# A change to a kernel

A Trainium2 kernel in raw Bass. Each change is traced through the code before it is run; then its result is given, and at the end why.

## The inputs

From the reference program:

~~~python
D_MODEL = 1024
BATCH = 1
SEQ = 256
DEPTH = 2
DA_HEADS = 4
DA_HEAD_DIM = 64
DA_WIDTH = DA_HEADS * 2 * DA_HEAD_DIM
CONV_CH = 512
CONV_WIDTH = 31
SB_HEADS = 8
SB_HEAD_DIM = 64
SB_WIDTH = SB_HEADS * SB_HEAD_DIM
N_BRANCH = 3
Q_BLOCK = 128
ROPE_THETA = 10000.0
MAX_POS_OFFSET = 1024
EPS = 1e-6
NEG_INF = -1e30
IN_SIZES = (DA_WIDTH, DA_WIDTH, DA_WIDTH, 2 * CONV_CH, SB_WIDTH, SB_WIDTH, SB_WIDTH, N_BRANCH * D_MODEL)
IN_COLS = sum(IN_SIZES)
IN_SPLITS = tuple(int(v) for v in np.cumsum(IN_SIZES)[:-1])
N_EXPERTS = 64
TOP_K = 8
N_GROUPS = 8
TOPK_GROUPS = 4
EXPERT_FF = 256
SHARED_FF = 256
ROUTED_SCALE = 2.5
EXPERT_BLOCK = 128
CTX_LEN = 256
GRID_W = 64
N_EVEN = (DEPTH + 1) // 2
N_ODD = DEPTH // 2
M_HEADS = 4
M_HEAD_DIM = D_MODEL // M_HEADS
M_WIDTH = M_HEADS * M_HEAD_DIM
M_CHUNK = 128
M_CONV = 3
P_WINDOWS = (2, 4, 8, 16)
P_GROUPS = len(P_WINDOWS)
P_GROUP_DIM = D_MODEL // P_GROUPS
P_WIDTH = P_GROUPS * P_GROUP_DIM
AB_WIDTH = M_WIDTH + P_WIDTH
def setup_inputs(seed=0):
    out = dict(first_inputs(seed))
    for name, value in second_inputs(seed + 1).items():
        if name != "x":
            out[name + "_2"] = value
    return out
def setup_inputs(seed=0):
    import zlib
    import numpy as np
    out = dict(_drawn_inputs(seed))
    spreads = {}
    factors = {'norm_mix_g': 4.078,
     'qn_g': 5.141,
     'kn_g': 6.735,
     'lam_q1': 4.167,
     'lam_k1': 6.063,
     'subln_g': 4.576,
     'b_dw': 5.315,
     'conv_ln_g': 6.273,
     'conv_ln_b': 8.0,
     'b_proj_b': 5.381,
     'g_pre_2': 3.778,
     'g_post_2': 7.163,
     'ab_mnorm_2': 22.421,
     'ab_pool_scale_2': 8.0,
     'c_sink_2': 64.0,
     'lam_q2': 2.858}
    for name, (base, spread) in spreads.items():
        noise = np.random.default_rng([zlib.crc32(name.encode()), seed]).standard_normal(out[name].shape)
        drawn = base * np.exp(spread * noise) if base else spread * noise
        out[name] = __import__('jax').numpy.asarray(drawn.astype(out[name].dtype))
    for name, factor in factors.items():
        out[name] = (out[name] * factor).astype(out[name].dtype)
    return out
~~~

## The kernel

This version passes the check below. Parts that the changes do not touch are left out, as marked.

~~~python
import math
from contextlib import ExitStack
import numpy as np
import concourse.bass as bass
from concourse import mybir
F32 = mybir.dt.float32
I32 = mybir.dt.int32
U32 = mybir.dt.uint32
ALU = mybir.AluOpType
ACT = mybir.ActivationFunctionType
AX = mybir.AxisListType.X
P = 128
D = 1024
NEG = -1.0e30
EPS = 1e-6
UNIT = 2048
# ... lines 17 to 20 left out
MORE = 36
# ... lines 22 to 34 left out
HEADS = (slice(0, 64), slice(64, P))
BOTH = (slice(0, SLOTS), slice(SLOTS, P))
LAM_INIT = [0.8 - 0.6 * math.exp(-0.3 * l) for l in range(LAYERS)]
PAUSE = "pause"
def room_for(r):
    return 2 * SLOTS if FIXED <= r < FIXED + ALONE else SLOTS if r < NARROW else SLOTS // 2
def passes():
    out, at = [], {1: FIXED, 2: FIXED + ALONE, 4: NARROW}
    for p, n in enumerate(ORDER):
        first = 2 * p
        if first >= FIXED:
            first = at[n]
# ... lines 47 to 52 left out
PASS = passes()
CONST_COLS = {}
def make_consts():
    p = np.arange(P)
    cols = []
    at = [0]
# ... lines 59 to 66 left out
    half = np.zeros((P, P))
# ... lines 68 to 83 left out
    before = np.where(p[:, None] < p[None, :], 0.0, NEG)
# ... lines 85 to 121 left out
        self.sem, self.name, self.table, self.ps, self.n = sem, name, table, ps, 0
# ... lines 123 to 130 left out
    def also(self, *key):
        assert key not in self.table, key
        self.table[key] = (self.sem, self.n)
    def all(self):
        return self.sem, self.n
class Kit:
    def __init__(self, nc, ctx, I, consts, out):
        self.nc, self.ctx, self.I, self.consts, self.out = nc, ctx, I, consts, out
        self.te, self.ac, self.ve, self.gp, self.sp = nc.tensor, nc.scalar, nc.vector, nc.gpsimd, nc.sync
        self.ev, self.ps = {}, {}
# ... lines 141 to 155 left out
        self.items, self.flat = [], {}
    def sem(self, name):
        return self.ctx.enter_context(self.nc.semaphore(name))
    def sb(self, name, shape):
        return self.ctx.enter_context(self.nc.sbuf_tensor(name, shape, F32))
    def bank(self, *until, only=None):
        if only is None:
            only = self.rot[self.turn % len(self.rot)]
            self.turn += 1
        for key in self.until[only]:
            sem, value = yield key
            if self.te_seen.get(sem.name, 0) < value:
                self.te.wait_ge(sem, value)
                self.te_seen[sem.name] = value
        self.until[only] = until
        return self.banks[only]
    def plan(self, key, units, parts, place=None):
# ... lines 173 to 185 left out
def run(K, programs, lasting=()):
# ... lines 187 to 194 left out
def step(stream):
    got = None
    while True:
        try:
            key = stream.send(got)
        except StopIteration:
            return False
        if key == PAUSE:
            return True
        got = yield key
def pause(n):
    for _ in range(n):
        yield PAUSE
def meet(K, eng, own, name, wait=True):
    K.ev[("end", name, own.name)] = own.all()
    if wait:
        for other in ("pe", "act", "dve", "pool"):
            sem, value = yield ("end", name, other)
            if value > 0 and not (other == "pe" and own.name == "pe"):
                eng.wait_ge(sem, value)
def products(te, o, pairs, first=True, last=True, lax=False):
    for i, (l, r) in enumerate(pairs):
        ins = te.matmul(o, l, r, start=(first and i == 0), stop=(last and i == len(pairs) - 1), skip_group_check=lax)
    return ins
class Arena:
    def __init__(self, K, at=0):
        self.K, self.at = K, at
# ... lines 222 to 231 left out
def memory(K):
    nc, ctx = K.nc, K.ctx
    late = CONST_COLS["band"][0]
    K.cst = K.sb("cst", [P, late + 2048])
    K.cst_place = K.cst[:, late:late + 2048]
    K.ring_t = K.sb("ring", [P, UNITS * UNIT])
    K.x_halves = K.sb("xT", [P, 2, 8, 256])
    K.xT = K.x_halves[:, 1]
    K.hT = K.sb("hT", [P, 4096])
    K.par = K.sb("par", [P, 938])
    K.by_rank = [K.sb("by_rank", [P, EXPERTS])[:, :].bitcast(I32)] * LAYERS
    K.ar = K.sb("ar", [P, AR_COLS])
    K.banks = [ctx.enter_context(nc.psum_tensor(f"ps{i}", [P, 512], F32)) for i in range(8)]
    K.wdw = [K.sb(f"wdw{l}", [P, 124]) for l in range(LAYERS)]
# ... lines 246 to 251 stand in the diff
    K.h = K.hT[:, 0:2048].rearrange("p (k t) -> p k t", k=8)
    K.merged = K.hT[:, 2048:4096].rearrange("p (k t) -> p k t", k=8)
    K.ident, K.ones = C(K, "ident"), C(K, "ones")
    at = [0]
    def col(n):
# ... lines 257 to 260 left out
    K.craw = col(24).rearrange("p (c k) -> p c k", c=3)
    K.cact = col(24).rearrange("p (c k) -> p c k", c=3)
    K.bmod = [col(48).rearrange("p (j k) -> p j k", j=6) for _ in range(LAYERS)]
    K.bmod2 = [col(24).rearrange("p (j k) -> p j k", j=3) for _ in range(2)]
    K.gmix, K.gffn, K.gpre, K.gpost = [[col(8) for _ in range(2)] for _ in range(4)]
    K.brow = [col(64) for _ in range(LAYERS)]
    K.bgate, K.sink = col(4), col(16)
    K.mods = [col(48).rearrange("p (c j k) -> p c j k", c=1, j=6) for _ in range(LAYERS)]
    K.mods2 = [col(48).rearrange("p (c j k) -> p c j k", c=2, j=3) for _ in range(2)]
    K.neglam, K.sublnS = [[col(1) for _ in range(LAYERS)] for _ in range(2)]
    K.lams, K.lexp = col(4), col(4)
    K.amix, K.affn = [[col(8) for _ in range(LAYERS)] for _ in range(2)]
    K.sc2, K.gt2 = [[col(16).rearrange("p (s k) -> p s k", s=2) for _ in range(2)] for _ in range(2)]
    K.e_x, K.t_x = [[col(MORE)] * LAYERS for _ in range(2)]
    K.e_int = [col(1).bitcast(I32) for _ in range(LAYERS)]
    K.n_int = [col(1).bitcast(I32) for _ in range(LAYERS)]
    K.ctx_st = col(4)
# ... lines 278 to 280 left out
def k_major(flat, n, k=8):
    return flat[:, 0:k * n].rearrange("p (k n) -> p k n", k=k)
def places(l):
# ... lines 284 to 286 left out
    for p, of in enumerate(PASS):
# ... lines 288 to 293 left out
        for name, free in (("up", up), ("down", down)):
            for r, _ in of:
                place = min(free, key=lambda k: free[k][0])
                assert free[place][0] < p
                out[name, r] = place, free[place][1]
                free[place] = p, (name, r)
                if place[0] == "consts":
                    out["consts"] = name, r
    return out
def ring_plan(K):
    I = K.I
# ... lines 305 to 313 stand in the diff
    def rows(key, w, k, units):
        src = w.rearrange("(c p) n -> p c n", c=k)
        K.plan(key, units, [(lambda f: k_major(f, src.shape[2], k), src)])
    def shared(l):
        K.plan(("up", l, EXPERTS), 2, [(lambda f: f[:, 0:UNIT], I["ws1"][l].rearrange("(p k) f -> p (k f)", k=8)),
                                       (lambda f: f[:, UNIT:2 * UNIT], I["ws3"][l].rearrange("(p k) f -> p (k f)", k=8))])
        K.plan(("down", l, EXPERTS), 1, [(lambda f: k_major(f, D, 2), I["ws2"][l].rearrange("(j p) n -> p j n", j=2))])
    def views(name, kind, u):
        if kind == "wide":
            return K.wbuf[u][0].rearrange("p m n -> p (m n)") if name == "up" else K.wbuf[u][1]
# ... lines 324 to 330 stand in the diff
            if l == 1 and p == CTX_AT - 1:
                K.plan(("ctx",), 1, [(lambda f: f.rearrange("p (i d) -> p i d", i=2), I["ctx_2"][0].rearrange(
                    "(i p) d -> p i d", p=P))], (K.hT[:, 0:2048], [("used", "down", 1, where["ctx"][1])]))
            for name in ("up", "down"):
                for r, _ in of:
                    (kind, u), before = where[name, r]
                    if name == "up":
                        parts = [(lambda f: f[:, 0:UNIT], ("w1", 8)), (lambda f: f[:, UNIT:2 * UNIT], ("w3", 8))]
                    else:
                        parts = [(lambda f: f[:, 0:UNIT], ("w2", 2))]
# ... lines 341 to 347 stand in the diff
            cols((name, l, j, q), I["w_mod" if name == "mod" else "w_mod_2"][l], j * D + q * 512, 512, 2)
    for j in (1, 0):
        mod("mod", 0, j)
    for l in range(LAYERS):
        for key in early_at(l, "norm"):
            mod(*key)
        for b, after in ((1, ("va", "ua")), (2, ("ug", "qc")), (0, (None, "qk")), (3, (None, "vc"))):
            for q in range(2):
# ... lines 356 to 369 stand in the diff
        shared(l)
        experts(l)
    abw = I["ab_w_in_2"][0]
    cols(("gates",), abw, 7 * D, 16, 1)
    rows(("poolw",), I["ab_pool_w_2"][0].rearrange("g c d -> (g c) d"), 8, 1)
    for g in range(4):
        cols(("pin", g), abw, 5 * D + g * 256, 256, 1)
# ... lines 377 to 389 left out
    K.loads = []
# ... lines 391 to 394 left out
        K.flat[key] = K.ring_t[:, pos * UNIT:(pos + units) * UNIT]
        K.loads.append((key, [("used", *x[2]) for x in under], [(dst(K.flat[key]), src) for dst, src in parts]))
        return pos + units
    for key, units, parts, place in K.items:
# ... lines 399 to 413 left out
def sp_program(K):
# ... lines 415 to 417 left out
    sp.dma_start(K.bmod[0], K.I["b_mod"][0].rearrange("(j p k) -> p j k", j=6, k=8)).then_inc(K.s_part, 16)
    sp.dma_start(K.gmix[0], by_feature(K.I["norm_mix_g"][0])).then_inc(K.s_part, 16)
    counts, expert = [0] * len(landed), {}
    for n, (key, under, parts) in enumerate(K.loads):
# ... lines 422 to 438 left out
def start_memory(K):
    arena = Arena(K, 10360)
    K.rows, K.lamrow, K.posi = arena(3, P), arena(8, 64), arena(256)
    K.posf, K.ang, K.rn, K.wrap = [arena(256) for _ in range(4)]
    K.rt0 = arena(2, 1024)
    K.xin = K.hT[:, 0:2048].rearrange("p (i d) -> p i d", i=2)
    I = K.I
    K.misc, at = [], 0
    K.misc_rows = []
    def row(key, src):
# ... lines 449 to 465 left out
    K.n_rows = at
    K.PM = {k: K.pmisc[:, o:o + n] for k, o, n in K.misc}
def act_params(K):
    ac, I = K.ac, K.I
# ... lines 470 to 473 left out
def pool_params(K):
    I = K.I
    K.gp.wait_ge(*(yield ("ring", "mod", 0, 1, 1)))
    def load(dst, src, slow=False):
        K.gp.dma_start(dst, src, allow_slow_non_contiguous=slow).then_inc(K.s_par, 16)
# ... lines 479 to 502 left out
def late_consts(K):
    late = CONST_COLS["band"][0]
    K.gp.wait_ge(*(yield ("used", *K.where[1]["consts"][:1], 1, K.where[1]["consts"][1])))
    K.gp.dma_start(K.cst[:, late:K.consts.shape[1]], K.consts[:, late:]).then_inc(K.s_late, 16)
def pe_mod_rows(K, name, l, j, col, only=None):
    te = K.te
    for q in range(2):
        w = k_major(K.flat[name, l, j, q], 512)
        b = yield from K.bank(("mod_row", name, l, j, q), only=only)
        te.wait_ge(*(yield ("ring", name, l, j, q)))
        for s in range(2):
            for t in range(4):
                ins = te.matmul(b[32 * t:32 * t + 32, :], col(2 * t + s), w[:, 2 * t + s, :], start=(s == 0),
                                stop=(s == 1))
        ins.then_inc(*K.pe("mod_ps", name, l, j, q, ps=b))
        K.pe.also("used", name, l, j, q)
        yield PAUSE
def first_cond(K):
    return lambda kk: K.cact[:, 0, kk:kk + 1].to_broadcast([P, 32])
def pe_mod_first(K, j):
    te, rows = K.te, pe_mod_rows(K, "mod", 0, j, first_cond(K))
    while (yield from step(rows)):
        pass
    for n in range(2):
        b = yield from K.bank(("mod", "mod", 0, j))
        if n == 0:
            te.wait_ge(*(yield ("mod_row", "mod", 0, j, 1)))
        for k in range(4):
# ... lines 531 to 553 stand in the diff
    for key in early_at(l, place):
# ... lines 555 to 567 stand in the diff
            K.ac.wait_ge(*(yield ("mod_kept", *parts[n - 2])))
        K.ac.activation(K.rt1[n % 2][:, q * 512:(q + 1) * 512], K.ps[("mod_ps", *parts[n], q)][:, :],
# ... lines 570 to 579 stand in the diff
            gp.wait_ge(*(yield ("mod_col", *parts[n - 4])))
        gp.dma_start(kept[0:r, :], K.rt1[n % 2][0::P // r, :]).then_inc(K.s_kept, 16)
        K.n_kept += 16
        K.ev["mod_kept", *key] = (K.s_kept, K.n_kept)
        gp.wait_ge(*K.ev["mod_kept", *key])
        gp.dma_start(col[:, 0:r, :], kept[0:r, :].rearrange("r (p k) -> p r k", k=8)).then_inc(K.s_col, 16)
        K.ev["mod_col", *key] = (K.s_col, K.n_kept)
def dve_mod_sum(K, dst, src, bias, key):
    ve = K.ve
    ve.tensor_reduce(dst, src, AX, ALU.add).then_inc(*K.dve())
    ve.wait_ge(*K.dve.all())
# ... lines 591 to 604 stand in the diff
            b = yield from K.bank(("xT0", c0, i, k0))
            for k in range(k0, k0 + 4):
                ins = K.te.transpose(b[:, (k - k0) * P:(k - k0 + 1) * P], src[:, i, k::8], K.ident)
            ins.then_inc(*K.pe("x_turned", c0, i, k0, ps=b))
def act_turned_in(K, c0):
    for i in range(2):
        for k0 in (0, 4):
            K.ac.wait_ge(*(yield ("x_turned", c0, i, k0)))
            K.ac.activation(K.x_halves[:, c0 // 256, k0:k0 + 4, i * P:(i + 1) * P],
                            K.ps["x_turned", c0, i, k0][:, :].rearrange("p (k t) -> p k t", k=4),
                            ACT.Copy).then_inc(*K.act("xT0", c0, i, k0))
def act_mod_first(K, j):
    for q in range(2):
        K.ac.wait_ge(*(yield ("mod_ps", "mod", 0, j, q)))
        dst = K.rt0[:, j, :].rearrange("p (k f) -> p f k", k=8)[:, q * 64:(q + 1) * 64, :]
        K.ac.activation(dst, K.ps["mod_ps", "mod", 0, j, q][:, :].rearrange("p (f k) -> p f k", k=8),
                        ACT.Copy).then_inc(*K.act("mod_row", "mod", 0, j, q))
def pe_start(K):
    te = K.te
# ... lines 624 to 627 left out
    te.wait_ge(*(yield ("cact",)))
    yield from pe_mod_first(K, 1)
    yield from pe_mod_first(K, 0)
def act_start(K):
    ac = K.ac
    ac.wait_ge(K.s_c, 48)
    ac.activation(K.cact, K.craw, ACT.Silu).then_inc(*K.act("cact"))
# ... lines 635 to 640 left out
def dve_mod_first(K, j):
    part = K.mods[0][:, 0, j, :]
    for n in range(2):
        K.ve.wait_ge(*(yield ("mod_turned", j, n)))
        src = K.ps["mod_turned", j, n][:, :].rearrange("p (k g r) -> p k g r", k=4, g=4)[:, :, :, 0]
        K.ve.tensor_reduce(part[:, 4 * n:4 * n + 4], src, AX, ALU.add).then_inc(*K.dve())
    K.ve.wait_ge(*K.dve.all())
    K.ve.tensor_tensor(part, part, K.bmod[0][:, j, :], ALU.add).then_inc(*K.dve("mod", "mod", 0, j))
# ... lines 649 to 652 left out
    te = K.te
# ... lines 654 to 662 left out
    ac = K.ac
# ... lines 664 to 671 left out
def dve_tables(K):
    ve, own = K.ve, K.dve.all
# ... lines 674 to 679 left out
    two_pi, magic, half = 2.0 * math.pi, 1.5 * 2.0 ** 23, 3.1415925
# ... lines 681 to 701 left out
    ve.tensor_scalar(rn, rn, half, -half, ALU.min, ALU.max).then_inc(*K.dve("cos_arg"))
    for l in range(LAYERS):
        for q in range(2):
            row = K.lamrow[:, 4 * l + 2 * q, :]
            ve.tensor_tensor(row, row, K.lamrow[:, 4 * l + 2 * q + 1, :], ALU.mult).then_inc(*K.dve())
            ve.wait_ge(*own())
            ve.tensor_reduce(K.lams[:, 2 * l + q:2 * l + q + 1], row, AX, ALU.add).then_inc(*K.dve())
# ... lines 709 to 716 left out
def act_norm_sum(K, tag, c0, n, sq, r, before, table=True):
    ac = K.ac
# ... lines 719 to 722 left out
        for key in before(k):
# ... lines 724 to 726 left out
    ac.activation(r, K.ps["norm_sum", tag][:, 0:n], ACT.Ln, bias=C(K, "eps"), scale=1.0 / D).then_inc(*K.act())
    ac.wait_ge(*K.act.all())
    ac.activation(r, r, ACT.Exp, scale=-0.5).then_inc(*K.act("rstd", tag))
# ... lines 730 to 736 left out
def act_norm(K, tag, c0, n, h, shift, sq, r, before, table=True):
# ... lines 738 to 744 left out
        ins = K.te.matmul(b[:, 0:n], K.ones, sq[:, k, :], start=(k == 0), stop=(k == 7))
    ins.then_inc(*K.pe("norm_sum", tag, ps=b))
def dve_norm(K, tag, c0, n, h, scale, r):
    ve = K.ve
# ... lines 749 to 755 left out
def dve_scale(K, dst, part, gain):
    K.ve.scalar_tensor_tensor(dst, part, 1.0, gain, ALU.add, ALU.mult).then_inc(*K.dve())
def layer_memory(K):
    arena = Arena(K)
    K.sq8, K.r1 = arena(8, 256), arena(256)
    arena = Arena(K)
    K.qR, K.kR = arena(4, 256), arena(4, 256)
    K.va, K.vc = arena(2, 512), arena(2, 512)
    K.hpad, K.acc = arena(4, 286), arena(4, 256)
    K.qc, K.kc = K.merged[:, 0:4, :], K.merged[:, 4:8, :]
    keep = arena.at
    K.q_raw, K.q_sq, K.q_t1, K.q_r = [[arena(2, 256) for _ in range(2)] for _ in range(4)]
    arena = Arena(K, keep)
    K.oa, K.oc = arena(4, 256), arena(4, 256)
    K.diff = [dict(s=arena(2, 256), a=arena(256), st=arena(8), at=arena(3, P), o=arena(256)) for _ in range(2)]
    K.stick_z, K.stick_e = [[arena(384) for _ in range(2)] for _ in range(2)]
    K.lnm, K.lnr = arena(256), arena(256)
    K.gate_b = arena(8, 256)
# ... lines 774 to 781 stand in the diff
    K.f_y, K.sg = [arena(256) for _ in range(3)], arena(8, 256)
def mix_ready(K, l):
    return (lambda k: ()) if l == 0 else (lambda k: (("res", l - 1, k), ("res", l - 1, k + 1)))
def in_halves(K, l, b):
    return [k_major(K.flat["in", l, b, q], 512) for q in range(2)]
def pe_pair(te, b, w, h, c0):
    for c in range(2):
        ins = products(te, b[:, c * 256:(c + 1) * 256],
                       [(w[:, kk, c0 + c * P:c0 + (c + 1) * P], h[:, kk, :]) for kk in range(8)])
    return ins
def pe_projections(K, l):
    te, h = K.te, K.h
# ... lines 794 to 801 left out
        for kk in range(8):
# ... lines 803 to 830 left out
    for it in range(4):
# ... lines 832 to 856 left out
    te = K.te
# ... lines 858 to 862 left out
def act_projections(K, l):
    ac = K.ac
# ... lines 865 to 898 left out
    for it in range(4):
        gain = K.PM["qn_g" if it < 2 else "kn_g", l]
        ac.wait_ge(*(yield ("q_ps", l, it)))
        ps = K.ps["q_ps", l, it][:, :].rearrange("p (c t) -> p c t", c=2)
# ... lines 903 to 907 left out
        ac.activation(K.q_raw[it % 2], ps, ACT.Copy, scale=gain).then_inc(*K.act("q_raw", l, it))
# ... lines 909 to 913 left out
    for pr in range(2):
        ac.wait_ge(*(yield ("kc_ps", l, pr)))
        ac.activation(K.kc[:, 2 * pr:2 * pr + 2, :], K.ps["kc_ps", l, pr][:, :].rearrange("p (c t) -> p c t", c=2),
                      ACT.Copy).then_inc(*K.act("kc", l, pr))
    for i in range(2):
        ac.wait_ge(*(yield ("vc_ps", l, i)))
        ac.activation(K.vc[:, i, :], K.ps["vc_ps", l, i][:, :], ACT.Copy).then_inc(*K.act("vc", l, i))
    yield from act_mod_early(K, l, "vc")
def dve_conv(K, l, n0, n1):
    ve = K.ve
    for n in range(n0, n1):
# ... lines 925 to 929 left out
        else:
            ve.wait_ge(*K.ev["conv", l, n - 4])
# ... lines 932 to 934 left out
def dve_projections(K, l):
    ve, own = K.ve, K.dve.all
# ... lines 937 to 950 left out
    at = 0
# ... lines 952 to 956 left out
    for it in range(4):
# ... lines 958 to 974 left out
        at += 9
# ... lines 976 to 982 stand in the diff
    gp.memset(K.hpad[:, :, 0:30], 0.0).then_inc(*K.pool("pad_zero", l))
    yield from pool_mods(K, l, 0, BEFORE_ROPE[l])
    cos = K.cosT[:, :].unsqueeze(1).to_broadcast([P, 2, 256])
    for it in range(4):
# ... lines 987 to 989 left out
def pe_diff(K, l, heads, banks):
    te, M, n = K.te, K.diff[heads[0]], 0
    for hd in heads:
        for i in range(2):
            w = (i + 1) * P
            for mp in range(2):
                b = yield from K.bank(("d_s", l, hd, i, mp), only=banks[n % 2])
                n += 1
                rows = slice(mp * 64, mp * 64 + 64)
# ... lines 999 to 1018 left out
        te.matmul(b[:, 0:256], K.ones, M["o"], start=True, stop=True).then_inc(*K.pe("d_ss", l, hd, ps=b))
        yield from pause(2)
def act_diff(K, l, heads):
    ac, M = K.ac, K.diff[heads[0]]
    s, st, at = M["s"], M["st"], M["at"]
    for hd in heads:
        for i in range(2):
# ... lines 1026 to 1033 left out
            ac.activation(at[:, i:2 * i + 1, :], K.ps["d_turned", l, hd, i][:, 0:w].rearrange("p (k t) -> p k t", k=i + 1),
                          ACT.Copy).then_inc(*K.act("d_at", l, hd, i))
# ... lines 1036 to 1048 left out
def dve_diff(K, l, heads):
    ve, own, M = K.ve, K.dve.all, K.diff[heads[0]]
    s, st, a = M["s"], M["st"], M["a"]
    mask = C(K, "causal")
    for hd in heads:
        for i in range(2):
            w = (i + 1) * P
            yield PAUSE
            for mp in range(2):
                ve.wait_ge(*(yield ("d_qk", l, hd, i, mp)))
                if mp == 0:
                    ve.wait_ge(*own())
                ve.scalar_tensor_tensor(s[:, mp, 0:w], K.ps["d_qk", l, hd, i, mp][:, 0:w], 0.125, mask[:, 256 - w:256],
                                        ALU.mult, ALU.add).then_inc(*K.dve("d_s", l, hd, i, mp))
            ve.wait_ge(*own())
            ve.tensor_reduce(st[:, 0:2], s[:, :, 0:w], AX, ALU.max).then_inc(*K.dve())
            ve.wait_ge(*own())
            ve.tensor_scalar(st[:, 2:4], st[:, 0:2], -1.0, None, ALU.mult).then_inc(*K.dve("d_neg", l, hd, i))
            yield from pause(2)
            ve.wait_ge(*(yield ("d_exp", l, hd, i, 1)))
            ve.reciprocal(st[:, 6:8], st[:, 4:6]).then_inc(*K.dve())
            ve.wait_ge(*own())
            if i == 1 or hd != heads[0]:
                ve.wait_ge(*(yield ("d_turned", l, *((hd, 0) if i == 1 else (heads[0], 1)))))
            ve.tensor_scalar(a[:, 0:w], s[:, 0, 0:w], st[:, 6:7], None, ALU.mult).then_inc(*K.dve())
            ve.tensor_tensor(st[:, 7:8], st[:, 7:8], K.neglam[l], ALU.mult).then_inc(*K.dve())
            ve.wait_ge(*own())
            ve.scalar_tensor_tensor(a[:, 0:w], s[:, 1, 0:w], st[:, 7:8], a[:, 0:w], ALU.mult,
                                    ALU.add).then_inc(*K.dve("d_a", l, hd, i))
            yield from pause(3)
        yield from pause(4)
        ve.wait_ge(*(yield ("d_rstd", l, hd)))
        ve.scalar_tensor_tensor(K.oa[:, hd, :], K.ps["d_pv", l, hd][:, 0:256], K.sublnS[l], M["a"], ALU.mult,
                                ALU.mult).then_inc(*K.dve("d_oa", l, hd))
def pe_stick(K, l, own_bank, banks):
    te, z, e = K.te, K.stick_z, K.stick_e
    for c in range(4):
        for u in range(2):
# ... lines 1087 to 1089 left out
            rows = slice(u * 64, u * 64 + 64)
# ... lines 1091 to 1113 left out
    ac, z, e = K.ac, K.stick_z, K.stick_e
# ... lines 1115 to 1134 left out
def dve_stick(K, l):
    ve, z, e = K.ve, K.stick_z, K.stick_e
    for c in range(4):
        yield PAUSE
        for u in range(2):
            ve.wait_ge(*(yield ("s_qk", l, c, u)))
            if c > 0:
                ve.wait_ge(*(yield ("s_a", l, c - 1, u)))
            ve.scalar_tensor_tensor(z[u], K.ps["s_qk", l, c, u][:, 0:384], 0.125, C(K, "before"), ALU.mult,
                                    ALU.add).then_inc(*K.dve("s_z", l, c, u))
        yield from pause(2)
        for u in range(2):
            ve.wait_ge(*(yield ("s_ln", l, c, u)))
            ve.scalar_tensor_tensor(e[u], z[u], 0.0, e[u], ALU.max, ALU.add).then_inc(*K.dve("s_l", l, c, u))
        yield from pause(2)
        for u in range(2):
            ve.wait_ge(*(yield ("s_sum", l, c, u)))
            ve.tensor_tensor(z[u], z[u], K.ps["s_sum", l, c, u][:, 0:384],
                             ALU.subtract).then_inc(*K.dve("s_log", l, c, u))
        yield from pause(3)
def pe_conv(K, l, bank):
# ... lines 1156 to 1158 left out
    products(K.te, b[:, 0:256], [(K.ones, K.acc[:, c, :]) for c in range(4)]).then_inc(*K.pe("c_sum", l, ps=b))
# ... lines 1160 to 1162 left out
    products(K.te, b[:, 0:256], [(K.ones, K.ob[:, c, :]) for c in range(4)]).then_inc(*K.pe("c_ss", l, ps=b))
    yield from pause(3)
def act_conv(K, l):
    ac = K.ac
    yield from pause(10)
    ac.wait_ge(*(yield ("c_sum", l)))
    ac.activation(K.lnm, K.ps["c_sum", l][:, 0:256], ACT.Copy, scale=1.0 / 512).then_inc(*K.act("c_mean", l))
# ... lines 1170 to 1176 left out
    ac.activation(K.lnr, K.lnr, ACT.Exp, scale=-0.5).then_inc(*K.act("c_rstd", l))
def dve_conv_end(K, l):
    ve = K.ve
    for n in range(92, 124, 4):
        dve_conv(K, l, n, n + 4)
        yield PAUSE
    yield from pause(3)
    ve.wait_ge(*(yield ("c_mean", l)))
    ve.tensor_tensor(K.acc, K.acc, K.lnm.unsqueeze(1).to_broadcast([P, 4, 256]),
                     ALU.subtract).then_inc(*K.dve("c_centred", l))
    yield from pause(4)
    ve.wait_ge(*(yield ("c_rstd", l)))
    ve.tensor_tensor(K.acc, K.acc, K.lnr.unsqueeze(1).to_broadcast([P, 4, 256]),
                     ALU.mult).then_inc(*K.dve("c_normed", l))
    yield PAUSE
def side_by_side(first, second, stick, conv, later):
    for f in (first, first, first, stick):
        yield from step(f)
    streams = [first, second, stick, conv, later]
    while streams:
        for f in list(streams):
            if not (yield from step(f)):
                streams.remove(f)
def pe_branches(K, l):
    K.te.wait_ge(*(yield ("rope", l, 3)))
    later = pe_beside(K, l)
    yield from side_by_side(pe_diff(K, l, (0, 2), (0, 1)), pe_diff(K, l, (1, 3), (2, 3)), pe_stick(K, l, 4, (6, 7)),
                            pe_conv(K, l, 5), later)
def act_branches(K, l):
    K.ac.wait_ge(*(yield ("rope", l, 3)))
    K.ac.preload_act_table_set(LN_EXP)
# ... lines 1208 to 1214 stand in the diff
        w = in_halves(K, l, 4 + br)
        for k in range(8):
            b = yield from K.bank(("gate_kept", l, br, k), only=5)
            if k % 4 == 0:
                te.wait_ge(*(yield ("ring", "in", l, 4 + br, k // 4)))
            products(te, b[:, 0:256], [(w[k // 4][:, kk, k % 4 * P:(k % 4 + 1) * P], h[:, kk, :])
# ... lines 1221 to 1227 stand in the diff
        if br == 1:
            for key in early_parts(l)[-2:]:
                K.ac.wait_ge(*(yield ("mod_kept", *key)))
        for k in range(8):
# ... lines 1232 to 1238 stand in the diff
    ready = (("d_oa", l, 2), ("d_oa", l, 3)), (("c_ob", l, 3),), (("s_oc", l, 3),)
    for br, o in enumerate((K.oa, K.ob, K.oc)):
        if br > 1:
            w = in_halves(K, l, 4 + br)
            for k in range(8):
                b = yield from K.bank(("gate", l, br, k))
                if k % 4 == 0:
                    te.wait_ge(*(yield ("ring", "in", l, 4 + br, k // 4)))
                products(te, b[:, 0:256], [(w[k // 4][:, kk, k % 4 * P:(k % 4 + 1) * P], h[:, kk, :])
# ... lines 1248 to 1253 stand in the diff
            te.wait_ge(*(yield key))
        for k in range(8):
# ... lines 1256 to 1264 stand in the diff
    for k in range(8):
        b = yield from K.bank(("mix_out", l, k))
        for kk in range(8):
# ... lines 1268 to 1273 left out
def act_merge(K, l):
    ac = K.ac
    yield from meet(K, ac, K.act, ("branches", l))
    for k in range(8):
        ac.activation(K.gate_a[:, k, :], K.gate_a[:, k, :], ACT.Sigmoid).then_inc(*K.act("gate", l, 0, k))
    ac.wait_ge(*(yield ("c_normed", l)))
    for c in range(4):
        ac.activation(K.ob[:, c, :], K.acc[:, c, :], ACT.Silu, bias=K.PM["conv_ln_b", l][:, c:c + 1],
                      scale=K.PM["conv_ln_g", l][:, c:c + 1]).then_inc(*K.act("c_ob", l, c))
# ... lines 1283 to 1302 stand in the diff
            if br == 0:
                ve.tensor_tensor(K.merged[:, k, :], K.gate_a[:, k, :], ps, ALU.mult).then_inc(*K.dve("proj", l, br, k))
                K.dve.also("merged", l, br, k)
                continue
            n += 1
            if br == 1:
                ins = ve.scalar_tensor_tensor(y, ps, K.PM["b_proj_b", l][:, k:k + 1], sg, ALU.add, ALU.mult)
            else:
                ins = ve.tensor_tensor(y, sg, ps, ALU.mult)
# ... lines 1312 to 1330 stand in the diff
    K.count, K.below = arena(1), arena(P)
    K.tok_w = arena(2, 64, 2)
    K.slot, K.slot_row = arena(PASSES + 1, 2), arena(GATHERED).bitcast(U32)
    K.posm_r, K.tok_w_r, K.count_r, K.order = arena(2, 64), arena(2, 64, 2), arena(1), arena(64)
    K.listed = arena(2, 4)
    keep = arena.at
    K.sc, K.bi, K.rep = arena(2, 64), arena(2, 64), arena(2, 64)
    K.s8, K.gs8, K.rank = arena(16, 8), arena(2, 8), arena(2, 8)
    K.cmp1, K.cmp2 = arena(2, 8, 8), arena(2, 8, 8)
    K.top8, K.den = arena(2, 8), arena(2)
    arena = Arena(K, keep + 1024)
    K.f_s, K.wT = [arena(2, P) for _ in range(2)], [arena(256) for _ in range(2)]
# ... lines 1343 to 1357 left out
    K.s_hx, K.s_gather = K.sem("hx_rows_kept"), K.sem("gathered")
# ... lines 1359 to 1659 left out
def pe_experts(K, l):
    for p in range(PASSES):
        wide = len(PASS[p]) < 4
# ... lines 1663 to 1792 left out
def dve_listing(K, l):
    ve, own = K.ve, K.dve.all
    nb, t1, se, nrow, over = K.nb, K.t1, K.se, K.nrow[0:MORE, :], K.over[0:MORE, :]
    row = C(K, "row")[0:MORE, :]
    found, first, none, t2 = [K.listed[0:MORE, n, 0:1] for n in range(2)] + [K.listed[0:MORE, n, 1:2] for n in range(2)]
# ... lines 1798 to 2026 left out
def second_memory(K):
# ... lines 2028 to 2052 left out
    rows, more = [arena(512) for _ in range(4)], K.cst[:, recip:recip + 768]
# ... lines 2054 to 2060 left out
    flat = K.x_halves.rearrange("p s k t -> p (s k t)")
# ... lines 2062 to 2166 left out
def pe_pools(K):
# ... lines 2168 to 2180 left out
    for g in range(4):
        w = k_major(K.flat["pin", g], 256)
        for c in range(2):
            if g == 0:
                b, cols = begun["pin", c], slice(256, 512)
            else:
                b, cols = (yield from K.bank(("pool_in", g, c))), slice(0, 512)
# ... lines 2188 to 2201 left out
        for c in range(2):
            if g == 0:
                b, cols = begun["pgate", c], slice(256, 512)
            else:
                b, cols = (yield from K.bank(("pool_gate", g, c))), slice(0, 512)
# ... lines 2207 to 2316 left out
def decayed(K, d, i, t0, t1):
    tile, first = K.Cd[d][i]
# ... lines 2319 to 2328 left out
def pe_outer(K, hd):
# ... lines 2330 to 2341 left out
    for c in range(2):
        b = yield from K.bank(("z_gate", hd, c), only=6 + c)
        for half in range(2):
            cols = slice(half * 256, half * 256 + 256)
# ... lines 2346 to 2559 left out
def pe_about_half(K, t, j):
    y, w = (K.ym, K.yp)[j], k_major(K.flat["about", j], D)
    for q in range(2):
# ... lines 2563 to 2566 left out
        ins = products(K.te, b[:, :], [(y[:, c, of_about(t)], w[:, c, q * 512:(q + 1) * 512]) for c in range(8)],
                       first=(j == 1), last=(j == 0), lax=True)
# ... lines 2569 to 3065 left out
~~~

## The check

Each version is built for the chip and then run in the instruction-level simulator with its race detector on. The run must end, and the outputs must be finite and agree with the reference within bounds. A version can fail by a data race, a semaphore race, a deadlock, NaN or inf, wrong values, a read of memory that it has not written, or a refusal by the build. The simulator fills memory that was never written with NaN and refuses most reads of bytes that still belong to an earlier tile.

## Change 1, to the kernel above

~~~diff
--- before.py
+++ after.py
@@ -246,6 +246,8 @@
     K.pmisc = K.sb("pmisc", [P, P])
     K.cosT, K.sinT = K.sb("cosT", [P, 256]), K.sb("sinT", [P, 256])
     K.landed = [K.sem(f"ring_landed{i}") for i in range(2 * UNITS)]
+    K.direct_kept = nc.dram_tensor("direct_kept", (10, D), F32).ap()
+    K.s_direct, K.s_direct_col, K.n_direct, K.n_direct_col = K.sem("direct_rows_kept"), K.sem("direct_cols"), 0, 0
     K.mod_kept = [nc.dram_tensor(f"mod_kept{i}", (8, D), F32).ap() for i in range(4)]
     K.s_more = [[K.sem(f"more_landed{l}{i}") for i in range(2)] for l in range(LAYERS)]
     K.more = [[Signal(K.sem(f"more_{n}{l}"), n, K.ev, K.ps) for n in ("pe", "act", "dve")] for l in range(LAYERS)]
@@ -305,9 +307,13 @@
     def cols(key, w, c0, n, units):
         src = w.rearrange("(p k) n -> p k n", k=8)[:, :, c0:c0 + n]
         K.plan(key, units, [(lambda f: k_major(f, n), src)])
-    def gate(l, b):
+    def gate(l, b, after=((), ())):
         for q in range(2):
             cols(("in", l, 4 + b, q), I["w_in"][l], (4 + b) * D + q * 512, 512, 2)
+            direct(l, after[q])
+    def direct(l, ns):
+        for _, j_l, j, q in direct_items(l, ns):
+            cols(("mod", j_l, j, q), I["w_mod"][j_l], j * D + q * 512, 512, 2)
     def half(key, w, q):
         src = w.rearrange("(k p) n -> p k n", k=8)[:, 4 * q:4 * q + 4, :]
         K.plan(key, 2, [(lambda f: k_major(f, D, 4), src)])
@@ -324,7 +330,9 @@
         return {"x": K.gate_a.rearrange("p k t -> p (k t)"), "h": K.hT[:, 0:2048], "consts": K.cst_place}[kind]
     def experts(l):
         where = K.where[l]
-        wide = [("proj_ps", l, 2, 7), ("mod", *later_parts(l)[-1])]
+        wide = [("proj_ps", l, 2, 7)], [("proj_ps", l, 2, 7), ("direct_kept", *direct_items(l)[-1])]
+        if l == 1:
+            wide[1].append(("mod", *early_parts(l)[-1]))
         first = {"wide": wide, "x": [("merged", l, 0, 7)], "h": [("h_turned", l, 1, 1)],
                  "consts": [("used", "down", 0, K.where[0]["consts"][1])] if l else []}
         for p, of in enumerate(PASS):
@@ -341,7 +349,8 @@
                     if kind in ("slot", "half", "last"):
                         place = kind, u
                     else:
-                        place = views(name, kind, u), [("used", before[0], l, before[1])] if before else first[kind]
+                        start = first[kind][u] if kind == "wide" else first[kind]
+                        place = views(name, kind, u), [("used", before[0], l, before[1])] if before else start
                     K.plan((name, l, r), len(parts), parts, place)
     def mod(name, l, j):
         for q in range(2):
@@ -356,14 +365,14 @@
                 cols(("in", l, b, q), I["w_in"][l], b * D + q * 512, 512, 2)
                 for key in early_at(l, after[q]):
                     mod(*key)
-        gate(l, 0)
-        gate(l, 1)
+        gate(l, 0, ((0,), (1,)))
+        gate(l, 1, ((2,), (3, 4)))
         for b, n in enumerate(("w_proj_a", "w_proj_b", "w_proj_c")):
             if b > 1:
-                gate(l, b)
+                gate(l, b, ((7, 8), (9, 10, 11)))
             rows(("proj", l, b), I[n][l], 4, 2)
-            for key in later_at(l, b):
-                mod(*key)
+            if b < 2:
+                direct(l, (5 + b,))
         for q in range(2):
             half(("out", l, q), I["w_out"][l], q)
         cols(("router", l), I["w_router"][l], 0, EXPERTS, 1)
@@ -531,23 +540,19 @@
             ins = te.transpose(b[:, k * P:(k + 1) * P], K.rt0[:, j, (4 * n + k) * P:(4 * n + k + 1) * P], K.ident)
         ins.then_inc(*K.pe("mod_turned", j, n, ps=b))
 def early_parts(l):
-    if l == 0:
-        return [("mod", 0, j) for j in range(2, 6)]
-    return [("mod", 1, j) for j in range(2, 6)] + [("mod2", 0, j) for j in range(3)]
-def later_parts(l):
-    return [("mod", 1, j) for j in range(2)] if l == 0 else [("mod2", 1, j) for j in range(3)]
-EARLY_AT = (("ua", "qc", "qk", "vc"), ("norm", "va", "ua", "ug", "qc", "qk", "vc"))
-LATER_AT = ((0, 1), (0, 0, 1))
+    return [("mod2", q, j) for q in range(2) for j in range(3)] if l == 1 else []
+def direct_parts(l):
+    return [("mod", 0, j) for j in range(2, 6)] + [("mod", 1, j) for j in range(2)] if l == 0 else [
+        ("mod", 1, j) for j in range(2, 6)]
+def direct_items(l, ns=range(12)):
+    items = [(*key, q) for key in direct_parts(l) for q in range(2)]
+    return [items[n] for n in ns if n < len(items)]
+EARLY_AT = (), ("norm", "va", "ua", "ug", "qc", "qk")
 def early_at(l, place):
     return [key for key, at in zip(early_parts(l), EARLY_AT[l]) if at == place]
-def later_at(l, br):
-    return [key for key, at in zip(later_parts(l), LATER_AT[l]) if at == br]
 def pe_mod(K, key):
-    if key[0] == "mod":
-        rows = pe_mod_rows(K, *key, first_cond(K))
-    else:
-        K.te.wait_ge(*(yield ("cact2",)))
-        rows = pe_mod_rows(K, *key, lambda kk: K.cact2[:, kk, :])
+    K.te.wait_ge(*(yield ("cact2",)))
+    rows = pe_mod_rows(K, *key, lambda kk: K.cact2[:, kk, :])
     while (yield from step(rows)):
         pass
 def pe_mod_early(K, l, place):
@@ -555,13 +560,13 @@
         yield from pe_mod(K, key)
 def act_mod(K, l, keys):
     for key in keys:
-        rows = act_mod_row(K, l, (early_parts(l) + later_parts(l)).index(key))
+        rows = act_mod_row(K, l, early_parts(l).index(key))
         while (yield from step(rows)):
             pass
 def act_mod_early(K, l, place):
     yield from act_mod(K, l, early_at(l, place))
 def act_mod_row(K, l, n):
-    parts = early_parts(l) + later_parts(l)
+    parts = early_parts(l)
     for q in range(2):
         K.ac.wait_ge(*(yield ("mod_ps", *parts[n], q)))
         if q == 0 and n >= 2:
@@ -570,10 +575,10 @@
                         ACT.Copy).then_inc(*K.act("mod_row", *parts[n], q))
         yield PAUSE
 def pool_mods(K, l, n0, n1):
-    gp, parts = K.gp, early_parts(l) + later_parts(l)
+    gp, parts = K.gp, early_parts(l)
     for n in range(n0, min(n1, len(parts))):
         key = parts[n]
-        r = 4 if key[0] == "mod" else 8
+        r = 8
         kept, col = K.mod_kept[n % 4], K.mcol[n]
         gp.wait_ge(*(yield ("mod_row", *key, 1)))
         if n >= 4:
@@ -591,14 +596,68 @@
     ve.tensor_tensor(dst, dst, bias, ALU.add).then_inc(*K.dve(*key))
 def dve_mod_part(K, l, key):
     name, q, j = key
-    col = K.mcol[(early_parts(l) + later_parts(l)).index(key)]
+    col = K.mcol[early_parts(l).index(key)]
     K.ve.wait_ge(*(yield ("mod_col", *key)))
-    if name == "mod":
-        dve_mod_sum(K, K.mods[q][:, 0, j, :], col[:, 0:4, :].rearrange("p t k -> p k t"), K.bmod[q][:, j, :], ("mod", *key))
-        return
     for c in range(2):
         dve_mod_sum(K, K.mods2[q][:, c, j, :], col.rearrange("p (t c) k -> p c k t", c=2)[:, c], K.bmod2[q][:, j, :],
                     ("mod", *key) if c == 1 else ())
+def direct_weights(K, item):
+    return k_major(K.flat[item], 512)
+def dve_direct(K, l, ns):
+    ve = K.ve
+    for item in direct_items(l, ns):
+        w = direct_weights(K, item)
+        ve.wait_ge(*(yield ("ring", *item)))
+        for k in range(8):
+            c = K.cact[:, 0, k:k + 1]
+            if k == 0:
+                ins = ve.tensor_scalar(w[:, 0, :], w[:, 0, :], c, None, ALU.mult)
+            else:
+                ve.wait_ge(*K.ev["direct", *item, k - 1])
+                ins = ve.scalar_tensor_tensor(w[:, k, :], w[:, k, :], c, w[:, k - 1, :], ALU.mult, ALU.add)
+            ins.then_inc(*K.dve("direct", *item, k))
+            yield PAUSE
+def pe_direct(K, l, ns, only=None):
+    te = K.te
+    for item in direct_items(l, ns):
+        w = direct_weights(K, item)
+        b = yield from K.bank(("direct_row", *item), only=only)
+        te.wait_ge(*(yield ("direct", *item, 7)))
+        for t in range(4):
+            ins = te.matmul(b[32 * t:32 * t + 32, 0:P], K.ones[:, 0:32], w[:, 7, t * P:(t + 1) * P], start=True, stop=True)
+        ins.then_inc(*K.pe("direct_ps", *item, ps=b))
+        K.pe.also("used", *item)
+def direct_row(K, l, item):
+    return K.direct_rows[(12 * l + direct_items(l).index(item)) % 3]
+def act_direct(K, l, ns):
+    for item in direct_items(l, ns):
+        n = 12 * l + direct_items(l).index(item)
+        K.ac.wait_ge(*(yield ("direct_ps", *item)))
+        if n >= 3:
+            K.ac.wait_ge(*(yield ("direct_kept", *(direct_items(0) + direct_items(1))[n - 3])))
+        K.ac.activation(direct_row(K, l, item), K.ps["direct_ps", *item][:, 0:P],
+                        ACT.Copy).then_inc(*K.act("direct_row", *item))
+def pool_direct(K, l, ns):
+    gp = K.gp
+    for item in direct_items(l, ns):
+        _, q_l, j, q = item
+        row = K.direct_kept[(direct_parts(0) + direct_parts(1)).index(item[:3]), :]
+        gp.wait_ge(*(yield ("direct_row", *item)))
+        gp.dma_start(row[q * 512:(q + 1) * 512].rearrange("(t c) -> t c", t=4),
+                     direct_row(K, l, item)[0::32, :]).then_inc(K.s_direct, 16)
+        K.n_direct += 16
+        K.ev["direct_kept", *item] = (K.s_direct, K.n_direct)
+        if q == 1:
+            gp.wait_ge(*K.ev["direct_kept", *item])
+            gp.dma_start(K.mods[q_l][:, 0, j, :], row.rearrange("(p k) -> p k", k=8)).then_inc(K.s_direct_col, 16)
+            K.n_direct_col += 16
+            K.ev["direct_col", *item[:3]] = (K.s_direct_col, K.n_direct_col)
+def dve_direct_bias(K, keys):
+    for key in keys:
+        _, q_l, j = key
+        K.ve.wait_ge(*(yield ("direct_col", *key)))
+        part = K.mods[q_l][:, 0, j, :]
+        K.ve.tensor_tensor(part, part, K.bmod[q_l][:, j, :], ALU.add).then_inc(*K.dve("mod", *key))
 def pe_turn_in(K, src, c0):
     for i in range(2):
         for k0 in (0, 4):
@@ -774,8 +833,8 @@
     both = K.gate_b.rearrange("p k t -> p (k t)")
     K.rt1 = [both[:, n * 1024:(n + 1) * 1024] for n in range(2)]
     K.mcol = [arena(8, 8) for _ in range(6)]
-    K.mcol += [arena(8, 8) for _ in range(4)]
     K.cact2 = arena(8, 32)
+    K.direct_rows = [arena(P) for _ in range(3)]
     K.gate_a = K.x_halves[:, 0]
     K.ob = K.hpad[:, :, 0:256]
     arena = Arena(K)
@@ -976,7 +1035,7 @@
     for pr in range(2):
         dve_conv(K, l, at, at + 14)
         at += 14
-BEFORE_ROPE = (2, 5)
+BEFORE_ROPE = (0, 5)
 def pool_projections(K, l):
     gp = K.gp
     gp.wait_ge(*(yield ("h", ("mix", l), 7, 0)))
@@ -1208,7 +1267,17 @@
     later = act_beside(K, l)
     yield from side_by_side(act_diff(K, l, (0, 2)), act_diff(K, l, (1, 3)), act_stick(K, l), act_conv(K, l), later)
 def dve_branches(K, l):
-    yield from side_by_side(dve_diff(K, l, (0, 2)), dve_diff(K, l, (1, 3)), dve_stick(K, l), dve_conv_end(K, l), pause(1))
+    yield from side_by_side(dve_diff(K, l, (0, 2)), dve_diff(K, l, (1, 3)), dve_stick(K, l), dve_conv_end(K, l),
+                            dve_beside(K, l))
+def dve_beside(K, l):
+    pieces = dve_direct(K, l, range(5))
+    for n in range(32):
+        for _ in range(2 if n >= 24 else 1):
+            yield from step(pieces)
+        yield PAUSE
+DIRECT_BESIDE = {(0, 5): (0,), (1, 1): (1,), (1, 5): (2,), (1, 7): (3,)}
+DIRECT_MERGE = {1: (6,), 3: (7,), 5: (8,), 6: (9,)}
+DIRECT_LAST = {1: (10,), 5: (11,)}
 def pe_beside(K, l):
     te, h = K.te, K.h
     for br in range(2):
@@ -1221,7 +1290,9 @@
                                        for kk in range(8)]).then_inc(*K.pe("gate_kept_ps", l, br, k, ps=b))
             if k % 4 == 3:
                 K.pe.also("used", "in", l, 4 + br, k // 4)
-            yield from pause(2)
+            yield PAUSE
+            yield from pe_direct(K, l, DIRECT_BESIDE.get((br, k), ()), only=5)
+            yield PAUSE
 def act_beside(K, l):
     yield PAUSE
     for br, kept in enumerate((K.gate_a, K.gate_b)):
@@ -1232,7 +1303,9 @@
             K.ac.wait_ge(*(yield ("gate_kept_ps", l, br, k)))
             K.ac.activation(kept[:, k, :], K.ps["gate_kept_ps", l, br, k][:, 0:256],
                             ACT.Copy).then_inc(*K.act("gate_kept", l, br, k))
-            yield from pause(2)
+            yield PAUSE
+            yield from act_direct(K, l, DIRECT_BESIDE.get((br, k), ()))
+            yield PAUSE
 def pe_merge(K, l):
     te, h = K.te, K.h
     K.ev["end", ("branches", l), "pe"] = K.pe.all()
@@ -1248,6 +1321,7 @@
                                            for kk in range(8)]).then_inc(*K.pe("gate_ps", l, br, k, ps=b))
                 if k % 4 == 3:
                     K.pe.also("used", "in", l, 4 + br, k // 4)
+                yield from pe_direct(K, l, DIRECT_MERGE.get(k, ()))
         w = k_major(K.flat["proj", l, br], D, 4)
         te.wait_ge(*(yield ("ring", "proj", l, br)))
         for key in ready[br]:
@@ -1256,9 +1330,11 @@
             b = yield from K.bank(("proj", l, br, k))
             products(te, b[:, 0:256], [(w[:, c, k * P:(k + 1) * P], o[:, c, :])
                                        for c in range(4)]).then_inc(*K.pe("proj_ps", l, br, k, ps=b))
+            if br == 2:
+                yield from pe_direct(K, l, DIRECT_LAST.get(k, ()))
         K.pe.also("used", "proj", l, br)
-        for key in later_at(l, br):
-            yield from pe_mod(K, key)
+        if br < 2:
+            yield from pe_direct(K, l, (4 + br,))
     w = [k_major(K.flat["out", l, q], D, 4) for q in range(2)]
     for q in range(2):
         te.wait_ge(*(yield ("ring", "out", l, q)))
@@ -1283,20 +1359,28 @@
     for k in range(8):
         ac.activation(K.sg[:, k, :], K.gate_b[:, k, :], ACT.Sigmoid).then_inc(*K.act("gate", l, 1, k))
     ac.wait_ge(*K.act.all())
-    for br in range(2):
-        yield from act_mod(K, l, later_at(l, br))
+    yield from act_direct(K, l, (4, 5))
     for k in range(8):
         ac.wait_ge(*(yield ("gate_ps", l, 2, k)))
         ac.wait_ge(*(yield ("merged", l, 1, k)))
         ac.activation(K.sg[:, k, :], K.ps["gate_ps", l, 2, k][:, 0:256], ACT.Sigmoid).then_inc(*K.act("gate", l, 2, k))
+        yield from act_direct(K, l, DIRECT_MERGE.get(k, ()))
+    for k in range(8):
+        yield from act_direct(K, l, DIRECT_LAST.get(k, ()))
 def dve_merge(K, l):
     ve, own, n = K.ve, K.dve.all, 0
     yield from meet(K, ve, K.dve, ("branches", l))
     for key in early_parts(l):
         yield from dve_mod_part(K, l, key)
     ve.wait_ge(*own())
+    pieces = dve_direct(K, l, range(5, 12))
     for br in range(3):
+        if br == 2:
+            while (yield from step(pieces)):
+                pass
         for k in range(8):
+            if br < 2:
+                yield from step(pieces)
             ve.wait_ge(*(yield ("proj_ps", l, br, k)))
             ve.wait_ge(*(yield ("gate", l, br, k)))
             ps, sg, y = K.ps["proj_ps", l, br, k][:, 0:256], K.sg[:, k, :], K.f_y[n % 3]
@@ -1312,19 +1396,21 @@
             ins.then_inc(*K.dve("proj", l, br, k))
             ve.wait_ge(*own())
             ve.tensor_tensor(K.merged[:, k, :], K.merged[:, k, :], y, ALU.add).then_inc(*K.dve("merged", l, br, k))
-    for key in later_parts(l):
-        yield from dve_mod_part(K, l, key)
+    yield from dve_direct_bias(K, direct_parts(l)[:4])
     ve.wait_ge(*own())
     for k in range(8):
         ve.wait_ge(*(yield ("out_ps", l, k)))
         x = K.xT[:, k, :]
         ve.scalar_tensor_tensor(x, K.ps["out_ps", l, k][:, 0:256], K.mods[l][:, 0, 2, k:k + 1], x, ALU.mult,
                                 ALU.add).then_inc(*K.dve("mix_out", l, k))
+        if k == 5:
+            yield from dve_direct_bias(K, direct_parts(l)[4:])
 def pool_branches(K, l):
     yield from pool_mods(K, l, BEFORE_ROPE[l] + 1, len(early_parts(l)))
+    yield from pool_direct(K, l, range(4))
 def pool_merge(K, l):
     K.ev["end", ("branches", l), "pool"] = K.pool.all()
-    yield from pool_mods(K, l, len(early_parts(l)), 16)
+    yield from pool_direct(K, l, range(4, 12))
 def moe_memory(K):
     arena = Arena(K)
     K.mk, K.posm = arena(2, 64), arena(2, 64)
~~~

### Trace

**1. Hunks in order.**
- Memory: DRAM `direct_kept` (10, D), semaphores `s_direct` and `s_direct_col`.
- Ring plan: `direct` items (2 units each) sit among the gate and projection weights. `wide` splits into two wait lists indexed by `u`.
- Mod lists: `early_parts(0)` is empty and `early_parts(1)` holds six `mod2` keys. `direct_parts` has 6 + 4 keys, so 12 + 8 items. The rows DMA keeps r = 8.
- New streams: `dve_direct`, `pe_direct`, `act_direct`, `pool_direct`, `dve_direct_bias`.
- `layer_memory`: `mcol` shrinks from 10 tiles to 6, `cact2` moves, three `direct_rows` of 128 columns appear.
- `BEFORE_ROPE` is (0, 5). Branch and merge programs gain direct calls on bank 5 or rotating banks.

**2. Arithmetic.** The plan loads `w[p,k,n] = W[8p+k, j*D+512q+n]`. DVE forms `w[:,7] = sum_k cact[:,0,k]*w[:,k]`. PE multiplies by `K.ones[:, 0:32]`, writing partitions 32t..32t+31, columns 0:128, from `w[:,7,128t:128t+128]`. The norm uses `K.ones` with scale 1/D, so it holds plain ones. Row 32t therefore holds outputs 128t..128t+127. The DMA takes `[0::32, :]`, 4 x 128, into `row[q*512:(q+1)*512]` viewed t=4. The return view `(p k)` gives `mods[p,k] = row[8p+k]`, matching `bmod` in `(j p k)`. Values agree.

**3. DVE chain.** Is the in-place sum safe on one engine? The Trainium skill's VectorE page warns that a same-engine read after write needs a semaphore. Each k > 0 runs `ve.wait_ge(*K.ev["direct", *item, k - 1])`, and k = 0 waits for the ring. That closes it. All operands are SBUF fp32 across 128 partitions; the four matmuls each write one quadrant with `start=True`. Legal.

**4. Step counts.** `dve_beside`: n = 0..23 gives 24 steps, n = 24..31 gives 16, total 40 = 5 items x 8. Item 0 ends at round 7, item 1 at 15, item 2 at 23, item 3 at 27, item 4 at 31. PE reaches item 0 at (0,5), round 11; item 1 at (1,1), round 19; item 2 at (1,5), round 27; item 3 at (1,7), round 31. Each sum is emitted before its consumer's round. In merge, br 0 does item 5, br 1 does item 6, and items 7..11 are drained before br 2. For l = 1, `n < len(items)` leaves 5, 6, 7. Each item 0..11 appears once on PE (0-3 beside, 4, 5, then 6-9, then 10, 11), likewise on ACT in the same order; Pool covers 0..3 and 4..11.

**5. Ring deadlock?** DVE blocks on items 7..11 before any br 2 projection. The order is in6q0, 7, 8, in6q1, 9, 10, 11, proj2. Loading 11 over an earlier entry needs that entry used. With room for six such entries it is in6q0, released after gate k = 3; with four it is item 8, released at k = 5. Both releases need only items 6..8, ACT's gates and br 1 merged values, all earlier on DVE. Item 5 at br 0 k 0 follows item 4 and proj0, not yet released, so three entries suffice there. `UNITS` is left out; only an implausibly tiny ring would close a cycle.

**6. PE/ACT on bank 5.** In round 11 PE needs `gate_kept(0,5)` before item 0. ACT's beside stream starts with one PAUSE, so it gives that event in round 11, after its diff, stick and conv steps. PE's corresponding streams also run before its beside stream. Some of these lines are left out, so the exact lags cannot be checked. ACT then emits item 0's copy one round later, and PE's next bank 5 request waits for it through `until`.

**7. ACT in merge.** Copies 4 and 5 come before gate 2. PE emits 4 after br 0 and 5 after br 1, whose DVE consumers need only sigmoids already issued. Copies 6..9 follow gates k = 1, 3, 5, 6 on both engines. Item 11 precedes the `out` products, so the bias at k = 5 is reachable. No cycle.

**8. Row reuse.** ACT waits `direct_kept` of n-3 for slot n % 3. At l = 1, n = 12 maps to index 9 of the joined list, layer 0's item 9. Good. The last row is protected from a wide load by `wide[1]`.

**9. Can a wait be met by another DMA?** Items q=0 and q=1 may be in flight together on `s_direct`, and item 3 on ACT waits for 16. The DMA page says that two DMAs sharing one semaphore may fill an intermediate count between them. On silicon that is a real weakness. Before the column read, Pool waits for the full total, so both halves are in DRAM. The intermediate waits are only the ACT reuse waits and the `direct_col` waits on DVE. The printed `mod_col` events have the same form: `s_col` takes several DMAs without a completion wait between them, and waits name intermediate totals. Since that version clears the race detector, Pool's queue appears to be counted in order there; this stays the main risk, not a proven fault.

**10. Bias.** `direct_col` precedes each add, and `ve.wait_ge(*own())` follows the first four before `mods[...,2,k]` is read. Layer 1's pair is signalled as `("mod","mod",1,j)`, the old name.

**11. Early mods.** Layer 1's places norm..qk match the plan. Pool does 0..4, then index 5 presumably in the left-out rope lines, as `BEFORE_ROPE[l] + 1` implies. Six `mcol` tiles suffice. ACT waits for the last two `mod_kept` before overwriting `gate_b`; layer 0 writes no `rt1`.

**12. Space and wide places.** The arena reaches 15240 + 384 + 256 + 384 = 16264 columns, against 16136 before, 512 bytes more. `AR_COLS` and `Arena` are left out, so no limit can be formed. `wide[0]` loses its old mod wait. The new direct rows sit at 15880..16264, the arena's end, consistent with `u = 1`; `wbuf` is also unseen.

**13. Weighing.** No certain fault appears. The riskiest access is ACT's overwrite of a direct row, closed by `direct_kept` n-3 if Pool DMA increments are taken in order. Next come the unseen arena bound and `wbuf` placement. The forecast is a pass.

Verdict before the run: it passes the check (chance of passing: 73 in 100).

### Result

The version failed with a semaphore race.

~~~text
SemaphoreRace: Activation (I-1885) waits for semaphore $140 direct_rows_kept >= 16, which can be met by Pool (I-1360) (incremented it to 16) and also by Pool (I-1360) (incremented it to 16), Pool (I-1594) (incremented it to 32), Pool (I-1806) (incremented it to 48): on hardware the wait may pass after either.
~~~

## Trying a fix

Step 9 names it: I-1885 waits for `direct_rows_kept` >= 16, and I-1594, to 32, is issued without a wait behind I-1360. Pool must wait after each row DMA; counts and waits elsewhere then stay valid. The column DMAs share `s_direct_col` the same way and get one too.

~~~diff
--- before.py
+++ after.py
@@ -648,9 +648,10 @@
         K.n_direct += 16
         K.ev["direct_kept", *item] = (K.s_direct, K.n_direct)
+        gp.wait_ge(*K.ev["direct_kept", *item])
         if q == 1:
-            gp.wait_ge(*K.ev["direct_kept", *item])
             gp.dma_start(K.mods[q_l][:, 0, j, :], row.rearrange("(p k) -> p k", k=8)).then_inc(K.s_direct_col, 16)
             K.n_direct_col += 16
             K.ev["direct_col", *item[:3]] = (K.s_direct_col, K.n_direct_col)
+            gp.wait_ge(*K.ev["direct_col", *item[:3]])
 def dve_direct_bias(K, keys):
     for key in keys:
~~~

Each later row or column DMA is now issued only after the full count of the one before, so its increments come after those that any earlier wait counted. Totals and signals are unchanged. Pool waits only for DMAs already issued, so no cycle can form. What remains is a second fault that the first one hid, in the arena bound or in a `wide` place over the direct rows, both resting on left-out lines. Chance of passing: 77 in 100.

The patched version passed the check.

The run confirms that both waits together pass the check; neither was run alone, nor was the patched version run on a chip. It cures the fault. A wait after each row DMA is one cure, not the only one: a separate semaphore for each DMA in flight would also keep the counts apart. q == 1 already had the wait, so the patch adds it for q == 0. "The column DMAs share `s_direct_col` the same way" goes too far: between two column DMAs Pool already waited for row DMAs issued behind the first, while nothing stood between the two row DMAs of a pair. No run shows that the column wait was needed. Given up are the overlap of the two halves' DMAs and Pool issuing past a column DMA. `pool_mods` shares `s_col` without such a wait.

## Why change 1 failed

The Trainium skill's DMA page decides it: two DMAs in flight on one semaphore can together fill an intermediate count before the first has landed. With two DMAs on one semaphore, an increment that the wait did not count is safe only when ordered after that wait or after the counted increments. Before the change, `gp.wait_ge(*K.ev["mod_kept", *key])` followed every row DMA in `pool_mods`. The page reports stale data on trn2 from this sharing, so a chip is exposed too: ACT could overwrite a row still being read.

The trace in hindsight. Step 9 found the wait and its partner ("item 3 on ACT waits for 16") and the page's rule, then kept them only as "the main risk, not a proven fault", because "Pool's queue appears to be counted in order there". That was inferred from `s_col`, not checked. The closer relative is `s_kept`, whose completion wait follows every row DMA. `pool_direct` has such a wait only under `if q == 1`, which shows the gap before any run. For `s_col` the printed lines hold no wait for a column DMA's completion until n reaches 4, and why the checker accepts that is not settled.

Step 8's "Good" checked only the index, and step 13 named the faulty wait as the closing line. Step 9's `direct_col` worry stays open, and no run reported it: successive column DMAs shared `s_direct_col` with intermediate waits by DVE, but Pool's wait for a row DMA issued behind the earlier column DMA stood between them, as in `pool_mods`. So `s_col` is a parallel for `s_direct_col`, not for `s_direct`, which is where step 9's comparison went wrong. In the patched version `gp.wait_ge(*K.ev["direct_col", *item[:3]])` after each column DMA settles the order either way.

To carry over. When a change adds DMAs that share one semaphore and a consumer waits for an intermediate total, look for a completion wait, or a chain through that consumer, before each later DMA is issued. Issue order on Pool's queue does not supply it.
